# A change to a kernel

A Trainium2 kernel in Tile. Each change is traced through the code before it is run; then its result is given, and at the end why.

## The inputs

From the reference program:

~~~python
D_MODEL = 1024
BATCH = 1
SEQ = 1024
DEPTH = 1
MEM_LEN = 256
EPS = 1e-6
GM_WIDTH = D_MODEL
GM_CHUNK = 128
GM_GROUP_CH = 128
GM_GROUPS = GM_WIDTH // GM_GROUP_CH
S5_WIDTH = D_MODEL // 2
S5_GROUP_CH = 16
S5_GROUPS = S5_WIDTH // S5_GROUP_CH
S5_STATE = 64
CA_HEADS = 4
CA_HEAD_DIM = D_MODEL // CA_HEADS
FFN_HIDDEN = ((8 * D_MODEL + 3 * 256 - 1) // (3 * 256)) * 256
IN_COLS = 2 * GM_WIDTH + S5_WIDTH + 2 * D_MODEL
SPLIT_POINTS = (2 * GM_WIDTH, 2 * GM_WIDTH + S5_WIDTH, 2 * GM_WIDTH + S5_WIDTH + D_MODEL)
kernel_name = 'hybrid_gmlp_s5_memxattn_block'
~~~

The reference program's inputs, by name, type and shape:

~~~text
x: float32 [1, 1024, 1024]
mem: float32 [1, 256, 1024]
g_mix_pre: float32 [1, 1024]
w_in: float32 [1, 1024, 4608]
gm_ln_g: float32 [1, 1024]
gm_ln_b: float32 [1, 1024]
gm_w_s: float32 [1, 8, 128, 128]
gm_b_s: float32 [1, 8, 128]
s5_lam_re: float32 [1, 32, 64]
s5_lam_im: float32 [1, 32, 64]
s5_log_step: float32 [1, 32]
s5_b_re: float32 [1, 32, 64, 16]
s5_b_im: float32 [1, 32, 64, 16]
s5_c_re: float32 [1, 32, 16, 64]
s5_c_im: float32 [1, 32, 16, 64]
s5_d: float32 [1, 32, 16]
s5_w_glu: float32 [1, 512, 512]
w_br_gm: float32 [1, 1024, 1024]
w_br_s5: float32 [1, 512, 1024]
w_mix_out: float32 [1, 1024, 1024]
g_mix_post: float32 [1, 1024]
g_ca_pre: float32 [1, 1024]
g_mem: float32 [1, 1024]
ca_w_q: float32 [1, 1024, 1024]
ca_w_kv: float32 [1, 1024, 2048]
ca_w_o: float32 [1, 1024, 1024]
g_ca_post: float32 [1, 1024]
g_ffn_pre: float32 [1, 1024]
ffn_w_gu: float32 [1, 1024, 5632]
ffn_w_down: float32 [1, 2816, 1024]
g_ffn_post: float32 [1, 1024]
~~~

## The kernel

This version passes the check below. Parts that the changes do not touch are left out, as marked.

~~~python
import math
from contextlib import ExitStack
import concourse.bass as bass
import concourse.tile as tile
from concourse import mybir
from concourse._compat import with_exitstack
from concourse.masks import make_identity
F = mybir.dt.float32
R = mybir.dt.float32r
BF = mybir.dt.bfloat16
I32 = mybir.dt.int32
AF = mybir.ActivationFunctionType
ALU = mybir.AluOpType
AX = mybir.AxisListType
P = 128
D = 1024
SEQ = 1024
MEM = 256
EPS = 1e-6
NG = 32
NST = 64
CH = 16
HID = 2816
NACT = 38
NWS = 8
NRAW = 3
LOOK = 3
NTAIL = 6
SIDES = ("A11", "S1", "S2", "S4", "A12", "S3", "A22")
MAGIC = 12582912.0
class Builder:
    def __init__(self, ctx, tc, ins):
        self.tc, self.nc, self.ins = tc, tc.nc, ins
        self.cp = ctx.enter_context(tc.tile_pool(name="cp", bufs=1))
        self.act = ctx.enter_context(tc.tile_pool(name="act", bufs=NACT))
        self.wr = ctx.enter_context(tc.tile_pool(name="wr", bufs=NRAW))
        self.ws = ctx.enter_context(tc.tile_pool(name="ws", bufs=NWS))
        self.pp = ctx.enter_context(tc.tile_pool(name="pp", bufs=8, space=bass.MemoryType.PSUM))
        self.dr = ctx.enter_context(tc.tile_pool(name="dr", bufs=1, space=bass.MemoryType.DRAM))
        self.jk = ctx.enter_context(tc.tile_pool(name="jk", bufs=2))
        self.stp = ctx.enter_context(tc.tile_pool(name="stp", bufs=8))
# ... lines 42 to 47 left out
    def slot(self, dt=F):
        return self.act.tile([P, 1024], dt, name="act", tag="act")
    def bank(self):
        return self.pp.tile([P, 512], F, name="ps", tag="ps")
    def bg(self, gen, delay=1):
        self.queue.append([self.now + delay, gen])
    def sub(self):
        self.now += 1
        for q in list(self.queue):
            if q[0] <= self.now:
                n = next(q[1], None)
                if n is None:
                    self.queue.remove(q)
                else:
                    q[0] = self.now + n
        self.pump()
    def drain(self):
        while self.queue:
            self.sub()
    def pump(self, n=1):
        while n and self.nsp < len(self.plan) and self.live < NWS - 1 and self.nsp < self.cur + LOOK:
            self.split()
            n -= 1
    def load(self):
        while self.nd < len(self.plan) and self.nd < self.nsp + NRAW:
            src, shape = self.plan[self.nd][1:]
            t = self.wr.tile([P, 1024], F, name="wr", tag="wr")
            v = t if len(shape) == 1 else t.rearrange("p (k c) -> p k c", k=shape[0])
            self.nc.sync.dma_start(v, src)
            self.raws[self.nd] = t
            self.nd += 1
    def split(self):
        self.load()
        t = self.raws.pop(self.nsp)
        hi = self.ws.tile([P, 1024], R, name="ws", tag="ws")
        lo = self.ws.tile([P, 1024], R, name="ws", tag="ws")
        self.nc.scalar.copy(hi, t)
        self.nc.vector.tensor_tensor(out=lo, in0=t, in1=hi.bitcast(F), op=ALU.subtract)
        shape = self.plan[self.nsp][2]
        if len(shape) == 2:
# ... lines 88 to 92 left out
    def get(self, key):
        assert self.plan[self.cur][0] == key, (self.plan[self.cur][0], key)
        while self.nsp <= self.cur:
            assert self.live < NWS - 1
            self.split()
        self.cur += 1
        return self.pairs.pop(self.cur - 1)
    def rel(self):
        self.live -= 2
    def rsqrt_ops(self, y, v, t):
        yield lambda: self.ts(y.bitcast(I32), v.bitcast(I32), -0.5, ALU.mult, 1597463007.0, ALU.add)
        for _ in range(3):
            yield lambda: self.stt(t, y, -0.5, y, ALU.mult, ALU.mult)
            yield lambda: self.tt(t, t, v, ALU.mult)
            yield lambda: self.stt(y, t, 1.5, y, ALU.add, ALU.mult)
    def tt(self, out, a, b, op):
        self.nc.vector.tensor_tensor(out=out, in0=a, in1=b, op=op)
    def stt(self, out, a, s, b, op0, op1):
        self.nc.vector.scalar_tensor_tensor(out=out, in0=a, scalar=s, in1=b, op0=op0, op1=op1)
    def ts(self, out, a, s1, op0, s2=None, op1=None):
        if s2 is None:
            self.nc.vector.tensor_scalar(out=out, in0=a, scalar1=s1, scalar2=None, op0=op0)
        else:
            self.nc.vector.tensor_scalar(out=out, in0=a, scalar1=s1, scalar2=s2, op0=op0, op1=op1)
    def round(self, out, x, f):
        self.ts(out, x, f, ALU.mult, MAGIC, ALU.add)
        self.ts(out, out, -MAGIC, ALU.add)
    def vexp(self, o, x, k, r, i):
# ... lines 121 to 128 left out
        self.round(r, k, 0.5)
        self.tt(k, k, r, ALU.subtract)
        for e in (r, k):
            self.ts(i, e, 127.0, ALU.add, 8388608.0, ALU.mult)
            self.tt(o, o, i.bitcast(F), ALU.mult)
    def vsincos(self, s, c, x, k, r, z, t):
# ... lines 135 to 156 left out
        self.tt(c, c, t, ALU.mult)
        self.tt(c, c, r, ALU.subtract)
        self.tt(s, s, t, ALU.mult)
        self.tt(s, s, k, ALU.add)
# ... lines 161 to 174 left out
    def s5_params_a(self):
# ... lines 176 to 186 left out
        self.dT = self.cp.tile([CH, NG], F, name="dT", tag="dT")
# ... lines 188 to 208 left out
        for lo, n in ((1, 1), (2, 2), (4, 4)):
# ... lines 210 to 213 left out
            self.tt(tmp[:, 0:n], sI, bI, ALU.mult)
            self.tt(oR, oR, tmp[:, 0:n], ALU.subtract)
            self.tt(oI, sR, bI, ALU.mult)
            self.tt(tmp[:, 0:n], sI, bR, ALU.mult)
# ... lines 218 to 231 left out
        self.tt(v, nr, li, ALU.mult)
        self.tt(u, u, v, ALU.subtract)
        self.tt(coI, u, den, ALU.mult)
        self.al, self.be = c(17), c(18)
# ... lines 236 to 244 left out
    def norm1(self, cs, sn, a, b):
        self.tt(a, cs, cs, ALU.mult)
        self.tt(b, sn, sn, ALU.mult)
        self.tt(a, a, b, ALU.add)
        self.ts(a, a, -0.5, ALU.mult, 1.5, ALU.add)
        self.tt(cs, cs, a, ALU.mult)
        self.tt(sn, sn, a, ALU.mult)
    def s5_params_b(self):
# ... lines 253 to 269 left out
        for q in range(10):
            yield 1 if q < 4 else 2
            if q:
                self.tt(a, cs, cs, ALU.mult)
                self.tt(b, sn, sn, ALU.mult)
                self.stt(sn, cs, 2.0, sn, ALU.mult, ALU.mult)
                self.tt(cs, a, b, ALU.subtract)
                self.norm1(cs, sn, a, b)
            if q < 3:
# ... lines 279 to 285 left out
            self.tt(tmp[:, 0:n], sI, bI, ALU.mult)
            self.tt(oR, oR, tmp[:, 0:n], ALU.subtract)
            self.tt(oI, sR, bI, ALU.mult)
            self.tt(tmp[:, 0:n], sI, bR, ALU.mult)
# ... lines 290 to 316 left out
    def s5_params_d(self):
# ... lines 318 to 335 left out
        self.tt(wv, bI, al, ALU.mult)
        self.tt(x2, x2, wv, ALU.subtract)
        self.s5bc = None
        self.tz = self.slot()
# ... lines 340 to 343 left out
    def s5_a(self, b):
        g = slice(4 * b, 4 * b + 4)
        S = self.s5s[b] = {}
# ... lines 347 to 366 left out
        self.tt(wv, y1, fQ, ALU.mult)
        self.tt(c2, c2, wv, ALU.subtract)
        yield 1
    def s5_b(self, b):
# ... lines 371 to 405 left out
    def s5_c(self, b):
# ... lines 407 to 415 left out
        self.tt(wv, lI, hI, ALU.mult)
        self.tt(cv, cv, wv, ALU.subtract)
        yield 2
        self.tt(sv, lR, hI, ALU.mult)
# ... lines 420 to 443 left out
    def s5_d(self, b):
        nc, S = self.nc, self.s5s.pop(b)
        uu, cc = S["u"], S["cc"]
        py = self.bank()
# ... lines 448 to 460 left out
    def mm(self, ps, a, b, start, stop, more=False):
        self.nc.tensor.matmul(ps, a, b, start=start, stop=stop, skip_group_check=more)
    def mm3(self, ps, a, b, first, last, more=False):
        self.mm(ps, a[0], b[0], first, False, more)
        self.mm(ps, a[0], b[1], False, False, more)
        self.mm(ps, a[1], b[0], False, last, more)
    def put(self, dst, src):
        self.nc.scalar.copy(dst[0], src)
        self.nc.vector.tensor_tensor(out=dst[1], in0=src, in1=dst[0].bitcast(F), op=ALU.subtract)
    def put_scaled(self, dst, src, col):
        self.nc.scalar.mul(dst[0], src, col)
        self.stt(dst[1], src, col, dst[0].bitcast(F), ALU.mult, ALU.subtract)
    def pair(self):
        return self.slot(R), self.slot(R)
    def tblock(self, ps, w, c, xs, n=8, every=2):
        for k in range(n):
            self.mm3(ps, (w[0][:, k, c:c + 128], w[1][:, k, c:c + 128]), xs(k), k == 0, k == n - 1)
            if k % every == every - 1:
                self.sub()
    def nblock(self, pss, w, k0, xs, last):
        for t, ps in enumerate(pss):
            for kk in range(2):
                self.mm3(ps, xs(k0 + kk, t), (w[0][:, kk], w[1][:, kk]), k0 + kk == 0, last and kk == 1)
            self.sub()
    def rms_ops(self, st, n):
        v, y, t = st[:, 8:8 + n], st[:, 16:16 + n], st[:, 24:24 + n]
        yield lambda: self.ts(v, st[:, 0:n], 1.0 / D, ALU.mult, EPS, ALU.add)
        yield from self.rsqrt_ops(y, v, t)
    def rms(self, st, n):
        for f in self.rms_ops(st, n):
            f()
        return st[:, 16:16 + n]
    def rms_slow(self, st, n, k=4):
        for j, f in enumerate(self.rms_ops(st, n)):
            f()
            if j % k == k - 1:
                yield 1
    def newst(self):
        return self.stp.tile([P, 64], F, name="st", tag="st")
    def square(self, src, col, n=1024):
        j = self.jk.tile([P, 1024], BF, name="jk", tag="jk", bufs=1)
        self.nc.scalar.activation(out=j[:, 0:n], in_=src, func=AF.Square, accum_out=col)
    def bcast(self, src):
        t = self.slot()
        self.nc.sync.dma_start(t, src.partition_broadcast(P))
        return t
    def turn(self, xs, gi, dst, ks=range(8)):
        for k in ks:
            ps = self.bank()
            for t, x in enumerate(xs):
                self.nc.tensor.transpose(ps[:, t * 128:t * 128 + 128], x[:, k * 128:k * 128 + 128], self.ident)
            self.put_scaled(dst(k), ps[:, 0:128 * len(xs)], self.gc[:, gi * 8 + k:gi * 8 + k + 1])
            yield 1
    def halves(self):
        return [[None] * 4, [None] * 4]
    def hv(self, tt, half, k, new=False):
        if tt[half][k // 2] is None:
            assert new
            tt[half][k // 2] = self.pair()
        o = (k % 2) * 512
        return tuple(x[:, o:o + 512] for x in tt[half][k // 2])
    def consts(self):
        nc, i = self.nc, self.ins
        self.ident = self.cp.tile([P, P], F, name="ident", tag="ident")
        make_identity(nc, self.ident)
        g = self.cp.tile([32, P], F, name="grow", tag="grow")
        for j, n in enumerate(("g_mix_pre", "g_ca_pre", "g_ffn_pre", "g_mem")):
            nc.sync.dma_start(g[8 * j:8 * j + 8], i[n][0].rearrange("(k p) -> k p", p=P))
        self.gc = self.cp.tile([P, 32], F, name="gc", tag="gc")
        ps = self.bank()
        nc.tensor.transpose(ps[:, 0:32], g, self.ident[0:32, 0:32])
        nc.vector.tensor_copy(self.gc, ps[:, 0:32])
    def make_plan(self):
        i, pl = self.ins, self.plan
        T = lambda key, w, c, n=128: pl.append((key, w[:, c:c + n].rearrange("(k p) c -> p k c", p=P), (w.shape[0] // P, n)))
        N = lambda key, w, c, kp: pl.append((key, w[256 * kp:256 * kp + 256, c:c + 512].rearrange("(k p) c -> p k c", p=P), (2, 512)))
# ... lines 537 to 569 left out
    def start(self):
        nc, i = self.nc, self.ins
        mem, x = i["mem"][0], i["x"][0]
        self.kvd = self.dr.tile([4, P, 1024], F, name="kvd", tag="kvd")
# ... lines 574 to 596 left out
        def xgen():
# ... lines 598 to 612 left out
            self.s5_load()
            self.bg(self.s5_gen(), 5)
        self.bg(xgen())
        for c in range(2):
            ks = self.slot()
# ... lines 618 to 637 left out
    def s5_gen(self):
# ... lines 639 to 664 left out
        for q in range(4):
            y = self.yq.pop(q)
            self.yT.append(self.pair())
            for jh in range(2):
# ... lines 669 to 694 left out
    def gates(self):
        nc = self.nc
        self.gd = {n: self.dr.tile([8, P, 1024], F, name=n + "d", tag=n + "d") for n in ("ga", "gb", "mb")}
# ... lines 698 to 709 left out
    def u_block(self, m):
        w = self.get(("u", m))
        u = self.us[m] = self.slot()
        for half in range(2):
            ps = self.bank()
            self.tblock(ps, w, 0, self.hs(half))
            self.nc.scalar.activation(out=u[:, half * 512:half * 512 + 512], in_=ps, func=AF.Gelu_apprx_tanh)
            if half:
                self.rel()
    def s5_out(self):
# ... lines 720 to 745 left out
        def lg(m):
            gb[m] = self.slot()
            nc.sync.dma_start(gb[m], self.gd["gb"][m])
        lg(0)
        late = None
        for m in range(8):
            if m < 7:
                lg(m + 1)
            if m % 2 == 0:
                w = self.get(("bs", m // 2))
            g = gb.pop(m)
            for half in range(2):
                o = slice(half * 512, half * 512 + 512)
# ... lines 759 to 767 left out
    def tmp(self):
        return self.jk.tile([P, 512], F, name="tm", tag="tm")
    def v_phase(self):
# ... lines 771 to 775 left out
        def ln(half):
# ... lines 777 to 780 left out
            for t in range(4):
                j = self.jk.tile([P, 1024], BF, name="jk", tag="jk", bufs=1)
# ... lines 783 to 796 left out
        for cb in range(2):
            ws = []
            for half in range(2):
# ... lines 800 to 810 left out
                if cb:
                    self.bg(ln(half))
        w = self.slot()
        nc.sync.dma_start(w.rearrange("p (g s) -> p g s", g=8), i["gm_w_s"][0].rearrange("g t s -> t g s"))
# ... lines 815 to 817 left out
        def wturn():
            for h in range(2):
                ps = self.bank()
                for g in range(4):
                    o = (4 * h + g) * 128
                    nc.tensor.transpose(ps[:, g * 128:g * 128 + 128], w[:, o:o + 128], self.ident)
                nc.scalar.copy(self.wt[:, h * 512:h * 512 + 512], ps)
                yield 1
        self.bg(wturn(), 9)
    def gm_phase(self):
        nc, i = self.nc, self.ins
        bs = self.bcast(i["gm_b_s"][0].rearrange("g t -> (g t)"))
        self.ygm = [None] * 8
        def gates(gs):
            for g in gs:
                yield from gate(g)
        def gate(g):
            y = self.pair()
            u, v = self.us.pop(g), self.vg[g]
            self.vg[g] = None
            for half in range(2):
# ... lines 839 to 851 left out
        for m in range(2, 8):
            self.u_block(m)
            if m >= 4:
                self.bg(gates({4: (0, 1), 5: (2, 3), 6: (4, 5), 7: (6,)}[m]))
        self.hT = None
        self.drain()
        for _ in gate(7):
            pass
    def merge(self):
        nc = self.nc
        ld = {}
        def lg(m):
            ld[m] = (self.slot(), self.slot())
            nc.sync.dma_start(ld[m][0], self.gd["ga"][m])
            nc.sync.dma_start(ld[m][1], self.gd["mb"][m])
        lg(0)
        self.mg = self.halves()
        for m in range(8):
            if m < 7:
                lg(m + 1)
            w = self.get(("a", m))
            g, b = ld.pop(m)
            for half in range(2):
                o = slice(half * 512, half * 512 + 512)
# ... lines 876 to 883 left out
    def proj(self, key, src, resid, gpost, spill, gi, sink=None):
# ... lines 885 to 913 left out
        for half in range(2):
            st = self.newst()
            if None in src[half]:
                self.drain()
            os_ = [self.slot() for _ in range(4)]
            xr = [self.slot() for _ in range(4)]
            for t in range(4):
                nc.sync.dma_start(xr[t], resid[4 * half + t])
            for cb in range(2):
                if sink and half and cb:
                    self.bg(self.f_preps())
                pss = [self.bank() for _ in range(4)]
                for kp in range(4):
                    w = self.get((key, half, cb, kp))
                    self.nblock(pss, w, 2 * kp, lambda k, t: tuple(s[:, t * 128:t * 128 + 128] for s in self.hv(src, half, k)), kp == 3)
                    self.rel()
                for t, ps in enumerate(pss):
                    self.square(ps, st[:, 40 + 4 * cb + t:41 + 4 * cb + t], 512)
                    nc.vector.tensor_copy(os_[t][:, cb * 512:cb * 512 + 512], ps)
            src[half] = None
            self.bg(chain(half, st, os_, xr))
        return dst
    def attention(self, hc):
        nc = self.nc
        kvs = [self.pair() for _ in range(4)]
        def lkv():
            for n in range(4):
                t = self.slot()
                nc.sync.dma_start(t, self.kvd[n])
                yield 6
                self.put(kvs[n], t)
        self.bg(lkv(), 12)
        kT = lambda h, dc: tuple(s[:, ((2 * h + dc) % 4) * 256:((2 * h + dc) % 4) * 256 + 256] for s in kvs[h // 2])
        vv = lambda mc, c: tuple(s[:, c * 128:c * 128 + 128] for s in kvs[2 + mc])
        q, o = self.halves(), self.halves()
        def qblock(half, m):
            w = self.get(("q", half, m))
            ps = self.bank()
            self.tblock(ps, w, 0, lambda k: self.hv(hc, half, k))
            self.put(self.hv(q, half, m, True), ps)
            self.rel()
        def head(half, h):
            e = self.slot()
            st = self.newst()
            ev = e.rearrange("p (t m) -> p t m", t=4)
            for b in range(2):
                ps = self.bank()
                for t in range(2):
                    for dc in range(2):
                        qq = self.hv(q, half, 2 * h + dc)
                        c = (2 * b + t) * 128
                        self.mm3(ps[:, t * 256:t * 256 + 256], tuple(s[:, c:c + 128] for s in qq), kT(h, dc), dc == 0, dc == 1)
                mx = st[:, 2 * b:2 * b + 2]
                nc.vector.tensor_reduce(out=mx, in_=ps.rearrange("p (t m) -> p t m", t=2), axis=AX.X, op=ALU.max)
                self.ts(mx, mx, -1.0 / 16, ALU.mult)
                for t in range(2):
                    k = 2 * b + t
                    nc.scalar.activation(out=ev[:, k], in_=ps[:, t * 256:t * 256 + 256], func=AF.Exp, scale=1.0 / 16,
                                         bias=st[:, k:k + 1], accum_out=st[:, 8 + k:9 + k])
                yield 1
            q[half][h] = None
            nc.vector.reciprocal(st[:, 16:20], st[:, 8:12])
            self.tt(ev, ev, st[:, 16:20].unsqueeze(2).to_broadcast([P, 4, 256]), ALU.mult)
            yield 3
            p = self.pair()
            for mc in range(2):
                ps = self.bank()
                for t in range(4):
                    c = t * 256 + mc * 128
                    nc.tensor.transpose(ps[:, t * 128:t * 128 + 128], e[:, c:c + 128], self.ident)
                self.put(tuple(s[:, mc * 512:mc * 512 + 512] for s in p), ps)
                yield 1
            yield 1
            for db in range(2):
                ps = self.bank()
                for mc in range(2):
                    self.mm3(ps, vv(mc, 2 * h + db), tuple(s[:, mc * 512:mc * 512 + 512] for s in p), mc == 0, mc == 1)
                self.put(self.hv(o, half, 2 * h + db, True), ps)
                yield 1
        def heads(half):
            def two(h):
                yield from head(half, h)
                yield from head(half, h + 2)
            self.bg(two(0))
            self.bg(two(1), 6)
        for m in range(8):
            qblock(0, m)
        heads(0)
        for m in range(8):
            qblock(1, m)
        self.drain()
        hc[0] = hc[1] = None
        heads(1)
        return o
    def fx(self, name, k, new=False):
        tt = self.fxs.setdefault(name, [None, None])
        if tt[k // 2] is None:
            assert new
            tt[k // 2] = self.pair()
        o = (k % 2) * 512
        return tuple(x[:, o:o + 512] for x in tt[k // 2])
    def f_sink(self, half, os_):
        nc = self.nc
        f = self.ff
        f[half] = [self.slot() for _ in range(4)]
        v = lambda h, k: f[h][k // 2][:, (k % 2) * 512:(k % 2) * 512 + 512]
        names = (("11", "21"), ("12", "22"))[half]
        for k in range(8):
            ps = self.bank()
            for t, x in enumerate(os_):
                nc.tensor.transpose(ps[:, t * 128:t * 128 + 128], x[:, k * 128:k * 128 + 128], self.ident)
            nc.scalar.mul(v(half, k), ps, self.gc[:, 16 + k:17 + k])
            if names[k // 4] != "12":
                self.put(self.fx(names[k // 4], k % 4, True), v(half, k))
            yield 1
        os_.clear()
        if half == 0:
            return
        yield 2
        for k in range(4):
            b11, b21, b12, b22 = v(0, k), v(0, k + 4), v(1, k), v(1, k + 4)
            self.tt(b11, b12, b11, ALU.subtract)
            self.tt(b12, b22, b12, ALU.subtract)
            self.tt(b22, b22, b11, ALU.subtract)
            self.tt(b21, b21, b22, ALU.subtract)
            yield 2
            for n, b in (("T1", b11), ("T3", b12), ("T2", b22), ("T4", b21)):
                self.put(self.fx(n, k, True), b)
                yield 1
            if k % 2:
                for h in range(2):
                    f[h][k // 2] = f[h][k // 2 + 2] = None
    def f_raw(self, kind, m):
        gu = self.ins["ffn_w_gu"][0]
        ld = lambda t, c: self.nc.sync.dma_start(t.rearrange("p (k c) -> p k c", k=8),
                                                 gu[:, c:c + 128].rearrange("(k p) c -> p k c", p=P))
        g, u = self.wr.tile([P, 1024], F, name="wr", tag="wr"), None
        ld(g, m * 128)
        if kind != "first":
            u = self.slot()
            ld(u, HID + m * 128)
        return g, u
    def f_prep(self, kind, raw):
        g, u = raw
        g0, g1 = g[:, 0:512], g[:, 512:1024]
        def op(src):
            while self.live >= NWS:
                yield 1
            t = self.ws.tile([P, 1024], R, name="ws", tag="ws")
            self.live += 1
            self.put((t[:, 0:512], t[:, 512:1024]), src)
            self.ops.append(t)
            yield 1
        if kind == "first":
            yield from op(g0)
            yield from op(g1)
            return
        u0, u1 = u[:, 0:512], u[:, 512:1024]
        s, d = self.tmp(), self.tmp()
        self.tt(d, u0, u1, ALU.add)
        if kind == "all":
            yield from op(g0)
            yield from op(d)
            self.tt(s, d, g0, ALU.subtract)
            yield from op(s)
            yield from op(g1)
        else:
            self.tt(s, d, g0, ALU.subtract)
            yield from op(s)
            yield from op(d)
        self.tt(d, g0, u0, ALU.subtract)
        yield from op(d)
        self.tt(s, g1, s, ALU.subtract)
        yield from op(s)
        yield from op(u1)
    def f_preps(self):
        while self.nd < len(self.plan):
            yield 1
        raw = self.f_raw(*self.todo[0])
        while self.nsp < len(self.plan):
            yield 1
        for j, (kind, m) in enumerate(self.todo):
            while kind != "first" and self.ff[1][3] is not None:
                yield 1
            nxt = self.f_raw(*self.todo[j + 1]) if j + 1 < len(self.todo) else None
            yield 1
            yield from self.f_prep(kind, raw)
            raw = nxt
    def ffn(self, out):
        nc = self.nc
        nm = HID // P
        np_ = nm // 2
        actd = self.dr.tile([7 * np_, P, 512], F, name="actd", tag="actd")
        at = lambda side, j: actd[SIDES.index(side) * np_ + j]
        late = []
        def store(*new):
            while late:
                nc.scalar.dma_start(*late.pop(0))
            late.extend(new)
        def sides(e, o, z, j):
            h0, h1 = slice(0, 512), slice(512, 1024)
            self.tt(z[:, h0], e[:, h1], o[:, h1], ALU.add)
            self.tt(z[:, h1], z[:, h0], e[:, h0], ALU.subtract)
            self.tt(e[:, h1], e[:, h0], e[:, h1], ALU.subtract)
            self.tt(e[:, h0], o[:, h0], z[:, h1], ALU.subtract)
            return (at("S1", j), z[:, h0]), (at("S2", j), z[:, h1]), (at("S3", j), e[:, h1]), (at("S4", j), e[:, h0])
        def prod(ps, name, first, drop):
            while not self.ops:
                self.sub()
            w = self.ops.pop(0)
            for k in range(4):
                self.mm3(ps, (w[:, k * 128:k * 128 + 128], w[:, 512 + k * 128:640 + k * 128]), self.fx(name, k),
                         first and k == 0, k == 3, not first)
                if k == 2:
                    self.sub()
            self.live -= 1
            if drop:
                del self.fxs[name]
            self.sub()
        even = []
        def first(m):
            b, c = self.bank(), self.bank()
            t = self.slot()
            prod(b, "11", True, False)
            nc.scalar.copy(t[:, 0:512], b)
            prod(c, "21", True, False)
            self.tt(t[:, 512:1024], c, t[:, 0:512], ALU.add)
            nc.scalar.activation(out=t[:, 512:1024], in_=t[:, 512:1024], func=AF.Silu)
            store((self.pd[m], t))
        def block(kind, m):
            end = m == nm - 1
            b, d = self.bank(), self.bank()
            if kind == "all":
                e = self.bank()
                o, z = self.slot(), self.slot()
                o0, o1, z0, sa = o[:, 0:512], o[:, 512:1024], z[:, 0:512], o[:, 0:512]
                prod(b, "11", True, end)
                nc.scalar.copy(o0, b)
                prod(d, "T1", True, end)
                nc.scalar.copy(o1, d)
                prod(b, "T2", False, end)
                nc.scalar.copy(z0, b)
                prod(e, "21", True, end)
                self.tt(o0, e, o0, ALU.add)
                nc.scalar.activation(out=o0, in_=o0, func=AF.Silu)
            else:
                if end:
                    del self.fxs["11"], self.fxs["21"]
                o, z = self.oz[m]
                o0, o1, z0, sa = o[:, 0:512], o[:, 512:1024], z[:, 0:512], z[:, 512:1024]
                prod(b, "T2", True, end)
                self.tt(z0, b, o0, ALU.add)
                prod(d, "T1", True, end)
                self.tt(o1, d, o0, ALU.add)
            prod(b, "T3", False, end)
            self.tt(o1, b, o1, ALU.add)
            prod(d, "22", False, end)
            self.tt(z0, d, z0, ALU.add)
            nc.scalar.activation(out=z0, in_=z0, func=AF.Silu)
            prod(b, "T4", False, end)
            if kind != "all":
                self.tt(o0, b, o0, ALU.add)
                self.tt(o0, o0, sa, ALU.mult)
            else:
                self.tt(o0, b, sa, ALU.mult)
            self.tt(o1, o1, z0, ALU.mult)
            j = m // 2
            if m % 2 == 0:
                even.append(o)
                store((at("A11", j), o0))
            else:
                store()
                store((at("A12", j), o0), (at("A22", j), o1), *sides(even.pop(), o, z, j))
        ops = []
        for j, (kind, m) in enumerate(self.todo):
            if kind == "first":
                first(m)
                continue
            while self.ff[1][3] is not None:
                self.sub()
            if m == nm - 1:
                self.bg(self.d_prep(actd, ops), 8)
            for k, n in self.todo[j:j + 2]:
                if k == "rest" and n not in self.oz:
                    o, z = self.oz[n] = self.slot(), self.slot()
                    nc.sync.dma_start(o[:, 0:512], self.pd[n][:, 0:512])
                    nc.sync.dma_start(z[:, 512:1024], self.pd[n][:, 512:1024])
            block(kind, m)
        self.fxs = None
        store()
        self.down(ops, out)
    def d_prep(self, actd, ops):
        nc = self.nc
        np_ = HID // P // 2
        dn = self.ins["ffn_w_down"][0]
        wd, al = {}, []
        n = len(SIDES) * np_
        h = slice(0, 512), slice(512, 1024)
        A, S = ALU.add, ALU.subtract
        def lw(s):
            p, k = divmod(s, np_)
            q = {0: (0, 0), 1: (0, 1), 2: (1, 1), 4: (1, 0)}.get(p)
            if q is None:
                return
            m = 2 * k + q[0]
            if m not in wd:
                wd[m] = self.slot()
            nc.sync.dma_start(wd[m][:, h[q[1]]], dn[m * P:m * P + P, h[q[1]]])
        def la(s):
            t = self.wr.tile([P, 1024], F, name="wr", tag="wr")
            al.append(t)
            c = min(2, n - s)
            nc.sync.dma_start(t[:, 0:c * 512].rearrange("p (m c) -> p m c", m=c), actd[s:s + c].rearrange("m p c -> p m c"))
        ahead = 6
        def sums():
            for first, f in ((np_ - 2, lambda: self.tt(a[:, h[0]], a[:, h[1]], a[:, h[0]], S)),
                             (2 * np_ - 2, lambda: self.tt(a[:, h[0]], b[:, h[1]], a[:, h[0]], S)),
                             (3 * np_, lambda: self.tt(a[:, h[1]], b[:, h[1]], a[:, h[1]], S)),
                             (4 * np_ + 1, lambda: self.tt(b[:, h[0]], b[:, h[0]], a[:, h[0]], S))):
                for k in range(np_):
                    a, b = wd[2 * k], wd.get(2 * k + 1)
                    yield first + k, f
            a = b = None
            yield n, None
        todo = sums()
        nxt = None
        for s in range(ahead):
            if s < 4 and s % 2 == 0:
                la(s)
            lw(s)
        for s in range(n):
            p, k = divmod(s, np_)
            end = s >= n - NTAIL
            while (len(ops) >= NTAIL) if end else (self.live > NWS - 2 or len(ops) >= 3):
                yield 1
            m, o = ((0, 0), (0, 0), (0, 0), (1, 1), (1, 0), (0, 1), (1, 0))[p]
            src = wd[2 * k + m][:, h[o]]
            if end:
                t, w = self.slot(R), self.slot(R)
            else:
                t, w = (self.ws.tile([P, 1024], R, name="ws", tag="ws") for _ in range(2))
                self.live += 2
            x = al[0][:, h[s % 2]]
            nc.scalar.copy(w[:, h[0]], src)
            nc.scalar.copy(t[:, h[0]], x)
            if s >= np_ - 2:
                nxt = nxt or next(todo)
                while nxt[0] <= s:
                    nxt[1]()
                    nxt = next(todo)
            self.tt(w[:, h[1]], src, w[:, h[0]].bitcast(F), S)
            self.tt(t[:, h[1]], x, t[:, h[0]].bitcast(F), S)
            ops.append((t, w))
            if s % 2:
                al.pop(0)
            if s + ahead < n:
                lw(s + ahead)
            if s % 2 == 0 and s + 4 < n:
                la(s + 4)
            t = w = x = src = None
            if p == 6:
                wd[2 * k] = wd[2 * k + 1] = None
            yield 1
    def down(self, ops, out):
        nc = self.nc
        np_ = HID // P // 2
        h = slice(0, 512), slice(512, 1024)
        A = ALU.add
        X, Y = ([self.bank() for _ in range(4)] for _ in range(2))
        xr = [None] * 8
        def take():
            while not ops:
                self.sub()
            return ops.pop(0)
        def mm(ps, op, t, first, last, more):
            a, w = op
            self.mm3(ps, (a[:, t * 128:t * 128 + 128], a[:, 512 + t * 128:640 + t * 128]), (w[:, h[0]], w[:, h[1]]), first, last, more)
        def run(ps, first, n=np_, then=None):
            for k in range(n):
                op = take()
                for t in range(4):
                    mm(ps[t], op, t, first and k == 0, k == np_ - 1, not first)
                    if then and k == np_ - 1:
                        then(t)
                    if t % 2:
                        self.sub()
                self.live -= 2
                op = None
        def quarters():
            s = self.slot(), self.slot()
            return [s[t // 2][:, h[t % 2]] for t in range(4)]
        def each(*fs, wait=1):
            for t in range(4):
                for f in fs:
                    f(t)
                    yield wait
        def lx(ts_):
            for t in ts_:
                xr[t] = self.slot()
                nc.sync.dma_start(xr[t], self.x2d[t])
        def finish(os_, st):
            yield from each(lambda t: self.tt(os_[t][:, h[0]], Y[t], p1[t], A))
            for t in range(4):
                self.square(os_[t], st[:, t:t + 1])
                yield 1
            yield from self.rms_slow(st, 4)
            r = st[:, 16:20]
            for t in range(4):
                self.stt(os_[t], os_[t], r[:, t:t + 1], gB, ALU.mult, ALU.mult)
                yield 1
                self.tt(os_[t], os_[t], xr[t], A)
                nc.gpsimd.dma_start(out[t * P:t * P + P], os_[t])
                xr[t] = os_[t] = None
                yield 2
            lx(range(4, 8))
        run(X, True)
        p1 = quarters()
        self.bg(each(lambda t: nc.scalar.copy(p1[t], X[t])))
        run(Y, True)
        p5 = quarters()
        self.bg(each(lambda t: nc.scalar.copy(p5[t], Y[t])))
        run(X, False)
        u2 = quarters()
        self.bg(each(lambda t: nc.scalar.copy(u2[t], X[t])))
        os_ = [self.slot() for _ in range(4)]
        run(Y, False, then=lambda t: nc.scalar.copy(os_[t][:, h[1]], Y[t]))
        self.bg(each(lambda t: self.tt(os_[t][:, h[1]], os_[t][:, h[1]], u2[t], A)))
        gB = self.bcast(self.ins["g_ffn_post"][0])
        lx(range(4))
        run(Y, True)
        u2 = None
        self.bg(finish(os_, self.newst()))
        os_ = None
        u3 = quarters()
        run(X, False, then=lambda t: nc.scalar.copy(u3[t], X[t]))
        st = self.newst()
        def mid():
            yield from each(lambda t: self.tt(p5[t], u3[t], p5[t], A),
                            lambda t: self.square(p5[t], st[:, 40 + t:41 + t], 512))
            self.ts(st[:, 40:44], st[:, 40:44], EPS * D, A)
            yield from each(lambda t: self.tt(p5[t], p5[t], gB[:, h[1]], ALU.mult))
        self.bg(mid())
        p1 = None
        run(X, False, np_ - NTAIL)
        o = quarters()
        tail = [take() for _ in range(NTAIL)]
        pend = None
        for t in range(4):
            for j, op in enumerate(tail):
                mm(X[t], op, t, False, j == NTAIL - 1, True)
                if j % 2:
                    self.sub()
                if j == 1 and pend:
                    pend()
            q, b = st[:, 44 + t:45 + t], st[:, 40 + t:41 + t]
            self.square(X[t], q, 512)
            self.tt(o[t], X[t], gB[:, h[0]], ALU.mult)
            v, z, r, w = (st[:, 4 * t + j:4 * t + j + 1] for j in range(4))
            self.ts(v, q, b, A, 1.0 / D, ALU.mult)
            self.ts(z, q, b, A, -0.5 / D, ALU.mult)
            self.ts(r.bitcast(I32), v.bitcast(I32), -0.5, ALU.mult, 1597463007.0, A)
            for _ in range(3):
                self.stt(w, r, z, r, ALU.mult, ALU.mult)
                self.stt(r, w, 1.5, r, A, ALU.mult)
            def pend(t=t, r=r):
                x = xr[4 + t]
                y = out[(4 + t) * P:(4 + t) * P + P]
                for q, c in ((o[t], h[0]), (p5[t], h[1])):
                    self.stt(q, q, r, x[:, c], ALU.mult, A)
                    nc.sync.dma_start(y[:, c], q)
        self.drain()
        pend()
    def go(self, out):
# ... lines 1387 to 1389 left out
        self.x1d = self.dr.tile([8, P, 1024], F, name="x1d", tag="x1d")
        self.x2d = self.dr.tile([8, P, 1024], F, name="x2d", tag="x2d")
# ... lines 1392 to 1407 left out
        self.pd = self.dr.tile([nm, P, 1024], F, name="pd", tag="pd")
# ... lines 1409 to 1411 left out
def block_kernel(ctx, tc, *aps):
    ins = dict(zip(_INS, aps))
    with tc.manual_schedule():
        Builder(ctx, tc, ins).go(aps[len(_INS)][0])
_INS = ['x', 'mem', 'g_mix_pre', 'w_in', 'gm_ln_g', 'gm_ln_b', 'gm_w_s', 'gm_b_s',
# ... lines 1417 to 1420 left out
_OUTS = [((1, 1024, 1024), 'float32')]
def kernel(**inputs):
# ... lines 1423 to 1429 left out
    for name in _INS:
        a = _np.ascontiguousarray(inputs[name])
        arrays[f"in_{name}_dram"] = a
        args.append(nc.dram_tensor(f"in_{name}_dram", a.shape, _mybir.dt.from_np(a.dtype), kind="ExternalInput").ap())
    for i, (shape, dtype) in enumerate(_OUTS):
        dt = _mybir.dt.from_np(_np.dtype(dtype))
        args.append(nc.dram_tensor(f"out_{i}_dram", shape, dt, kind="ExternalOutput").ap())
# ... lines 1437 to 1439 left out
    got = tuple(r.results[0][f"out_{i}_dram"] for i in range(len(_OUTS)))
    return got[0]
~~~

## The check

Each version is built for the chip and then run in the instruction-level simulator with its race detector on. The run must end, and the outputs must be finite and agree with the reference within bounds. A version can fail by a data race, a semaphore race, a deadlock, NaN or inf, wrong values, a read of memory that it has not written, or a refusal by the build. The simulator fills memory that was never written with NaN and refuses most reads of bytes that still belong to an earlier tile. Tile gives a tile its slot at its first write; tiles of one tag take their slots in the order in which the code first writes them, while other ready work may be reordered; a deadlock over slots is found when the kernel is built.

## Change 1, to the kernel above

~~~diff
--- before.py
+++ after.py
@@ -1112,11 +1112,13 @@
             late.extend(new)
         def sides(e, o, z, j):
             h0, h1 = slice(0, 512), slice(512, 1024)
-            self.tt(z[:, h0], e[:, h1], o[:, h1], ALU.add)
-            self.tt(z[:, h1], z[:, h0], e[:, h0], ALU.subtract)
-            self.tt(e[:, h1], e[:, h0], e[:, h1], ALU.subtract)
-            self.tt(e[:, h0], o[:, h0], z[:, h1], ALU.subtract)
-            return (at("S1", j), z[:, h0]), (at("S2", j), z[:, h1]), (at("S3", j), e[:, h1]), (at("S4", j), e[:, h0])
+            for side, out, a, b, f in (("S1", z[:, h0], e[:, h1], o[:, h1], ALU.add), ("S2", z[:, h1], z[:, h0], e[:, h0], ALU.subtract),
+                                       ("S3", e[:, h1], e[:, h0], e[:, h1], ALU.subtract), ("S4", e[:, h0], o[:, h0], z[:, h1], ALU.subtract)):
+                yield 1
+                self.tt(out, a, b, f)
+                store((at(side, j), out))
+            yield 1
+            store()
         def prod(ps, name, first, drop):
             while not self.ops:
                 self.sub()
@@ -1183,7 +1185,8 @@
                 store((at("A11", j), o0))
             else:
                 store()
-                store((at("A12", j), o0), (at("A22", j), o1), *sides(even.pop(), o, z, j))
+                store((at("A12", j), o0), (at("A22", j), o1))
+                self.bg(sides(even.pop(), o, z, j), 2)
         ops = []
         for j, (kind, m) in enumerate(self.todo):
             if kind == "first":
~~~

### Trace

**Step 1. The diff, hunk by hunk.**
- Hunk 1 turns `sides` from a function returning four (DRAM row, SBUF slice) tuples into a generator. It touches `e`, `o`, `z` ("act" slots), the DRAM tile `actd`, and the list `late` through `store`. Each trip yields, computes one of S1, S2, S3, S4, and calls `store((at(side, j), out))`. A last yield and a bare `store()` follow.
- Hunk 2: after an odd block `store` takes only A12 and A22, and `self.bg(sides(even.pop(), o, z, j), 2)` queues the rest. No PSUM bank, tag or shape changes.

**Step 2. When the generator runs.** `bg` appends `[self.now + delay, gen]`, and `sub` advances an entry when `q[0] <= self.now`. Counting subs from the end of the odd block:
- Sub 1: nothing.
- Sub 2: the tuple is built and `yield 1` returns.
- Sub 3: S1 is computed. `store` issues the pending A12 and A22 and leaves S1 in `late`.
- Sub 4: S2 is computed, S1 issued.
- Sub 5: S3 is computed, S2 issued.
- Sub 6: S4 is computed, S3 issued, then the final `yield 1`.
- Sub 7: `store()` issues S4, the generator ends, and `self.queue.remove(q)` drops it.

Names: `out` is a local of `sides`, so the `out` passed to `self.down(ops, out)` is untouched. `b` and `f` are locals too.

**Step 3. Do the four sums keep their values?** The order is S1 `z0 = e1 + o1`, S2 `z1 = z0 - e0`, S3 `e1 = e0 - e1`, S4 `e0 = o0 - z1`. These are the removed lines in the same order, with the same operands. The tuple holds slices, not values, so S2 reads the `z0` that S1 wrote.

Could a block change `e`, `o` or `z` in between? The next block takes either fresh `self.slot()` tiles or its own `self.oz[m]`, made for another `m`. `even.pop` has removed `e` already. Nothing printed writes these three between subs 1 and 6.

**Step 4. Is a DRAM store's source overwritten too early?** S4 writes `e[:, h0]`, the source of A11. That A11 entry went into `late` at the even block, and the odd block's bare `store()` issues it before `sides` is queued. S4's write therefore follows the DMA in the code, and Tile draws the write-after-read wait. A12 reads `o0` and A22 reads `o1`, and no side writes `o`. S1 is stored from `z0` and S2 from `z1`; neither half is written again. The sources hold.

**Step 5. Can two owners mix up `late`?** `store` empties `late` before extending it, so no entry is lost whoever calls. The next even block has at least five `prod` calls of two subs each: 10 subs for "rest", 14 for "all". The generator ends at sub 7, before that block's `store((at("A11", j), o0))`. Were a "first" to come next, with its 4 subs, its `store` would merely issue an S entry sooner. The order of `todo` is left out, but no order loses a row.

**Step 6. The last pair: does `d_prep` read a row before it is written?** Here `nm = 22`, `np_ = 11`, and for m = 21, j = 10. In the `SIDES` order its rows are S1 = 21, S2 = 32, S4 = 43 and S3 = 65; A12 is 54 and A22 is 76. After the loop, `store()` issues A12 and A22. The S rows now come only inside `down`. A read placed in the code ahead of its store would find memory never written.

`d_prep` is queued with delay 8 before block 21. It issues `la(0)` and `la(2)` at its start. At even s it issues `la(s + 4)`, and it stops at `len(ops) >= 3`. Before `down` takes anything it has at most done s = 0, 1, 2, so `la(4)` and `la(6)` are out: rows 0 to 7, all A11.

In `down`, op K is taken, `len(ops)` falls to 2, and s = K + 3 is made. `live` is then 6 (two queued pairs and one in use), which does not exceed `NWS - 2`. Each op gives two subs.
- First trip: K = 0 makes s = 3, with no `la`.
- K = 3 makes s = 6, with `la(10)` covering rows 10 and 11. Row 10 (A11, j = 10) was issued in block 21; row 11 is S1 of j = 0, long issued.
- K = 13 makes s = 16, with `la(20)` covering rows 20 and 21. This is past 26 subs into `down`.

Row 21 is issued at sub 4 and all S rows by sub 7. The margin is about 20 subs, and waiting in `take` only adds subs to both. S2, S4 and S3 rows are read later still. The store precedes the load in the code, so Tile orders the DMA from the Activation queue before the one from SP. The Trainium skill says a DMA that reads what an earlier one wrote must wait for its completion semaphore, and Tile makes that wait for a tracked tile.

**Step 7. Slots: can a longer hold of `e`, `o`, `z` deadlock?** In the middle of the run, the six old entries stayed in `late` until the next block's `store`, 10 or 14 subs later. Now the tiles go at sub 7, so the hold is shorter.

At the end, the old code freed them before `down`; now three slots live 7 subs into `down`. By then `self.fxs = None`, so the feature pairs (7 names of 2 pairs, 28 slots) are gone. `lw` reaches at most the eleven even `wd` tiles in that window, since p = 0 and p = 1 use only `2 * k`. The first `quarters()` comes after 22 subs. Eleven plus three lies far under `NACT = 38`, and later phases, with `wd` toward 22 plus quarters, are unaffected. What `self.oz` keeps is the same before and after.

**Step 8. Queue neighbours.** On ScalarE, `dma_start` of S1 in the last pair now stands among `d_prep`'s copies and waits for a VectorE sum earlier in the code. That sum waits only for earlier work, so no cycle forms. Operand legality: all four are fp32 SBUF-to-SBUF `tensor_tensor` from partition 0, so the two-quadrant hang of the Trainium skill's VectorE page does not arise.

**Step 9. Forecast.** No fault was found. The riskiest access is `la(20)` reading S1 row 21. It is closed by `len(ops) >= 3` in `d_prep`, which keeps that load past sub 26, while `store` inside `sides` issues the row at sub 4. The version is expected to pass.

Verdict before the run: it passes the check (chance of passing: 91 in 100).

### Result

The version passed the check.

## Why change 1 passed

A near version produced NaN or inf:

~~~text
NonfiniteError: actd_8131 has 65536 nan elements, 50%
~~~

From that version to this one:

~~~diff
--- before.py
+++ after.py
@@ -1118,4 +1118,6 @@
                 self.tt(out, a, b, f)
                 store((at(side, j), out))
+            yield 1
+            store()
         def prod(ps, name, first, drop):
             while not self.ops:
~~~

The easiest place to break is the final flush of `late`. `store` issues only what the previous call left, so the `store` that follows S4 issues S3 and leaves S4 in `late`. After odd blocks in mid-run a later block's `store` would flush it. After m = 21 the `store()` behind the loop runs when only A12 and A22 are pending, because `sides` has merely been queued. No `store` call follows in `down`, so only the generator's own `yield 1` and `store()` send that S4.

The near version lacks exactly those two lines. Its missing row is S4 for j = 10: index 3 * 11 + 10 = 43 of `actd`. `la(42)` loads rows 42 and 43, 131072 elements, and one row is 128 * 512 = 65536. The message's 65536 NaN, 50%, fits that load; the message does not name the row, so this is likely. In the passing version S4 goes at sub 7, while `la(42)` comes at s = 38, which needs op 35 taken, some 70 subs into `down`. The rule, that a pending entry needs one more `store` call, comes from the code.

On a chip. No chip run of this version is shown, and a pass in the simulator leaves that open.

The trace in hindsight. The outcome was reached for a sound reason. Step 2 decided it with "Sub 7: `store()` issues S4", and step 6 carried that into the last pair with "all S rows by sub 7". Step 9 ranked `la(20)` as the riskiest access; the near run shows that the unflushed S4 row was the more fragile one. Recounted: 2 subs per `prod`, 10 and 14 per block, 26 subs before `la(20)`, 28 feature slots, 22 subs before the first `quarters()`. The comparison of hold times in step 7 rests on `todo` and `self.oz`, whose set-up is left out. The pass settles the doubts about slots and load order in the simulator.

To carry over. When deferred stores that are issued one call late move into a background generator, check that a flush still comes after the generator's last entry in the final trip, not only in trips that another block follows.
